# A change to a kernel

A Trainium2 kernel in raw Bass. Each change is traced through the code before it is run; then its result is given, and at the end why.

## The inputs

From the reference program:

~~~python
D_MODEL = 1024
BATCH = 1
SEQ = 512
DEPTH = 1
DEC_BATCH = 8
DEC_SEQ = 8
PAST_LEN = 1024
PAGE_SIZE = 128
GLA_HEADS = 4
GLA_DK = 64
GLA_DV = 128
GLA_GATE_RANK = 16
GLA_TAU = 16.0
GLA_CHUNK = 64
NSA_HEADS = 8
NSA_KV_HEADS = 2
NSA_GROUP = NSA_HEADS // NSA_KV_HEADS
NSA_HD = 64
CMP_LEN = 32
CMP_STRIDE = 16
SEL_BLOCK = 64
N_SEL = 8
WINDOW = 512
NSA_QBLOCK = 128
N_EXPERTS = 32
TOP_K = 4
D_EXPERT = 1024
SWIGLU_LIMIT = 7.0
SWIGLU_ALPHA = 1.702
MOE_BLOCK = 128
RMS_EPS = 1e-6
NEG_INF = -1e30
FORCE_SCORE = 1e4
GLA_QK_WIDTH = GLA_HEADS * GLA_DK
GLA_WIDTH = GLA_HEADS * GLA_DV
NSA_WIDTH = NSA_HEADS * NSA_HD
NSA_KV_WIDTH = 2 * NSA_KV_HEADS * NSA_HD
IN_SPLITS = (GLA_QK_WIDTH, GLA_QK_WIDTH, GLA_WIDTH, GLA_WIDTH, GLA_GATE_RANK,
             NSA_WIDTH, NSA_KV_WIDTH, NSA_KV_WIDTH, NSA_KV_WIDTH, 3 * NSA_HEADS)
D_IN = sum(IN_SPLITS)
MIX_WIDTH = GLA_WIDTH + NSA_WIDTH
kernel_name = "hymba_gla_nsa_moe_adaln_step"
~~~

The reference program's inputs, by name, type and shape:

~~~text
x_prompt: float32 [1, 512, 1024]
x_sample: float32 [8, 8, 1024]
c_prompt: float32 [1, 1024]
c_sample: float32 [8, 1024]
cache_cmp: float32 [1, 80, 128, 2, 2, 64]
cache_sel: float32 [1, 80, 128, 2, 2, 64]
state_win: float32 [1, 8, 512, 2, 2, 64]
state_gla: float32 [1, 8, 4, 64, 128]
page_table: int32 [8, 8]
w_ada: float32 [1, 1024, 6144]
b_ada: float32 [1, 6144]
g_mix: float32 [1, 1024]
g_ffn: float32 [1, 1024]
w_in: float32 [1, 1024, 2856]
w_a2: float32 [1, 16, 256]
b_a: float32 [1, 256]
g_gla: float32 [1, 128]
phi_pe: float32 [1, 2, 32, 64]
phi_w: float32 [1, 2, 2048, 64]
w_out: float32 [1, 1024, 1024]
w_router: float32 [1, 1024, 32]
b_router: float32 [1, 32]
w_gate: float32 [1, 32, 1024, 1024]
b_gate: float32 [1, 32, 1024]
w_up: float32 [1, 32, 1024, 1024]
b_up: float32 [1, 32, 1024]
w_down: float32 [1, 32, 1024, 1024]
b_down: float32 [1, 32, 1024]
g_final: float32 [1024]
~~~

## The kernel

This version passes the check below. Parts that the changes do not touch are left out, as marked.

~~~python
from contextlib import ExitStack
import numpy as np
import concourse.bass as bass
from concourse import mybir
F32 = mybir.dt.float32
F32R = mybir.dt.float32r
BF16 = mybir.dt.bfloat16
I32 = mybir.dt.int32
U32 = mybir.dt.uint32
ALU = mybir.AluOpType
ACT = mybir.ActivationFunctionType
AX = mybir.AxisListType
P = 128
D = 1024
KT = D // P
SEQ = 512
NSEQ, TS = 8, 8
# ... lines 18 to 20 left out
ST = NT - 1
# ... lines 22 to 24 left out
NE, TOPK, DE = 32, 4, 1024
# ... lines 26 to 30 left out
ARENA = 53200
# ... lines 32 to 37 left out
DIN = C_NG + 3 * KVH * GRP
# ... lines 39 to 82 left out
class Core:
    def __init__(self, nc, ctx, io):
        self.nc, self.ctx, self.io = nc, ctx, io
        self.arena_at = (nc.sbuf_base + 31) // 32 * 32
        self.arena = ctx.enter_context(nc.sbuf_tensor("arena", [P, ARENA], F32))
# ... lines 88 to 90 left out
    def sem(self, name, carry=False):
        s = self.nc.alloc_semaphore(name=name)
        (self.carried if carry else self.sems).append(s)
        return s
# ... lines 95 to 103 left out
    def take(self, words):
        at = self.top
        self.top += (words + 7) // 8 * 8
        return self.arena[:, at:at + words]
# ... lines 108 to 111 left out
    def __init__(self, core, at, end, tensor=None):
        self.tensor, self.at, self.end = core.arena if tensor is None else tensor, at, end
    def take(self, words):
        at = self.at
        self.at += (words + 7) // 8 * 8
        assert self.at <= self.end, (self.at, self.end)
        return self.tensor[:, at:at + words]
def linker(engine, sem, count=None):
    count = [0] if count is None else count
    def link(ins):
        count[0] += 1
        ins.then_inc(sem, 1)
        engine.wait_ge(sem, count[0])
    return link
# ... lines 126 to 137 left out
    own = Stack(core, core.z0, core.z0 + 2 * KT * CW)
    core.e1, core.e2, core.cum, core.kend = (own.take(2 * NTOK).rearrange("p (j n) -> p j n", j=2) for _ in range(4))
    core.dec = own.take(32).rearrange("p (j c) -> p j c", j=2)
    core.z_gla = own.at
def project(core):
    nc, io, ps = core.nc, core.io, core.psum
# ... lines 144 to 147 left out
    own = Stack(core, core.z0, ARENA)
    CH = KT * CW
# ... lines 150 to 189 left out
    s_const, s_c, s_x, s_b, s_g = (core.sem(n) for n in ("const_in", "c_in", "x_in", "b_ada_in", "g_mix_in"))
# ... lines 191 to 207 left out
    s_l, s_lg, s_cum, s_df = (core.sem(n) for n in ("softplus", "log_gate", "cum_ready", "to_end"))
    s_sig, s_gr, s_gate = (core.sem(n) for n in ("r_sigmoid", "r_gated", "gate_ready"))
    s_dve, s_act = core.sem("dve_p1"), core.sem("act_p1")
    core.s_const = s_const
    core.mod_d = nc.dram_tensor("modulation", [9, 6 * D], F32).ap()
    core.s_modout = core.sem("mod_out", carry=True)
    core.phi = core.arena[:, 0:2 * GAPS * P].rearrange("p (c l n) -> p c l n", c=2, l=GAPS)
    core.s_phi = core.sem("phi_in", carry=True)
    def loads_of(c):
        return c // 3 + (0 if c % 3 == 0 else 1)
    with nc.Block() as block:
# ... lines 219 to 359 left out
        def _(dve):
# ... lines 361 to 422 left out
            def upper(n):
# ... lines 424 to 618 left out
def gla(core):
    nc, io, ps = core.nc, core.io, core.psum
    proj, feat, mix = core.proj, core.feat, core.mix
    ident = core.const("ident")
    own = Stack(core, core.z_gla, core.z1 - 2 * DV - NSEQ * 2 * DV)
    CH = SEQ // CHUNK
# ... lines 625 to 627 left out
    kt = own.take(NT * 256).rearrange("p (t n) -> p t n", t=NT)
# ... lines 629 to 645 left out
    s_atp, s_att, s_u, s_s, s_o = (core.sem(n) for n in ("att_ps", "att_ready", "upd_ps", "state_ready", "o_ps"))
    s_kb, s_ub, s_dec, s_sb = (core.sem(n) for n in ("kb_ready", "updb_ps", "stateb_decayed", "stateb_ready"))
    s_osb, s_sq, s_ssq = (core.sem(n) for n in ("o_copied", "o_squared", "o_sumsq"))
    s_dve, s_act = core.sem("dve_p2"), core.sem("act_p2")
    core.s_kvout = core.sem("kv_stored", carry=True)
    core.n_kvout = 0
# ... lines 652 to 654 left out
    PAIRS = [(0, 2 * P), (2 * P, 2 * P), (SEQ, NTOK - SEQ)]
    def qk_ps(p, k):
        bank, at, n = (2 * p + k, 0, PAIRS[p][1]) if p < 2 else (7, 128 * k, PAIRS[p][1])
# ... lines 658 to 662 left out
    def att_at(t, e):
        bank, i = (e + 2 * (t // 2), t % 2) if t < ST else (4 + e, 0)
        n = TILES[t][1]
        return ps[0:n, bank, 256 * i:256 * i + 2 * n].rearrange("p (j n) -> p j n", j=2)
    def kt_at(t):
        bank, i = (6 + t // 2, t % 2) if t < ST else (4, 0)
        return ps[0:TILES[t][1], bank, 256 * i:256 * i + 256]
    def update_at(c):
        bank = (6 if c < CH // 2 else 0) + c % 2
        i = c % (CH // 2) // 2
        return ps[:, bank, 256 * i:256 * i + 256].rearrange("p (j v) -> p j v", j=2)
    def update_b_at(b):
        bank = (6 if b < NSEQ // 2 else 0) + b % (NSEQ // 2) // 2
        return ps[:, bank, 256 * (b % 2):256 * (b % 2) + 256].rearrange("p (j v) -> p j v", j=2)
    def out_at(t, e):
        bank, i = (2 + 2 * (t // 2) + e, t % 2) if t < ST else (4 + e, 0)
        return ps[0:TILES[t][1], bank, 256 * i:256 * i + 256].rearrange("p (j v) -> p j v", j=2)
    half = [slice(0, 64), slice(64, 128)]
    with nc.Block() as block:
# ... lines 682 to 868 left out
        def _(dve):
# ... lines 870 to 949 left out
            for i in range(2):
                bank = (6, 0)[i]
# ... lines 952 to 961 left out
    own = Stack(core, 0, core.z_consts)
    own.take(2 * GAPS * P)
    early = own.take(SLOTS // 2 * 512).rearrange("p (u n) -> p u n", u=SLOTS // 2)
    core.pages = [early[:, i, :] for i in range(SLOTS // 2)]
    core.pe_in = own.take(P)
    core.page_no = own.take(64).bitcast(I32)
    core.r4 = own.take(2 * GH * NT).rearrange("p (a t h) -> p a t h", a=2, t=NT)
    core.keep(core.s_phi)
    core.s_pageno = core.sem("page_numbers_in", carry=True)
    core.s_page = [[core.sem(f"page_in{i}_{u}", carry=True) for u in range(2)] for i in range(SLOTS)]
# ... lines 972 to 980 left out
    own = Stack(core, GQF * NTOK + 2 * SEQ // P * 256, GAF * NTOK, flat)
    core.identb, core.identx, core.causalx = (own.take(P // 2).bitcast(BF16) for _ in range(3))
    core.kzc = own.take(KVH * NCMP_P)
    own = Stack(core, GAF * NTOK + 2 * P, NF * NTOK, flat)
    core.maskb = own.take((P + 256 + 8 + 8 * NCMP_P) // 2).bitcast(BF16)
    core.qs = core.mix[:, ST, 512:1024].rearrange("p (b n) -> p b n", b=NSEQ)
def compress(core):
    nc, io, ps = core.nc, core.io, core.psum
    proj, ident = core.proj, core.const("ident")
    own = Stack(core, core.z0, core.z1)
    NB = NCMP_S
    core.kc = own.take((NSEQ + 1) * NB).rearrange("p (s n) -> p s n", n=NB)
    core.vc = own.take((NSEQ + 1) * P).rearrange("p (s n) -> p s n", n=P)
    kc, vc = core.kc, core.vc
    core.z_att = own.at
    phi, pe_in = core.phi, core.pe_in
    late = own.take(SLOTS // 2 * 512).rearrange("p (u n) -> p u n", u=SLOTS // 2)
    core.pages = pages = core.pages + [late[:, i, :] for i in range(SLOTS // 2)]
# ... lines 999 to 1003 left out
    whole = own.take(2 * 2 * 296).rearrange("p (u c n) -> p u c n", u=2, c=2)
# ... lines 1005 to 1012 left out
    s_acc, s_part, s_whole, s_kc, s_vt = (core.sem(n) for n in ("sums_ps", "other_half_moved", "halves_added", "kc_ready", "vT_ready"))
# ... lines 1014 to 1035 left out
    s_norm, s_sq, s_ssq, s_ln, s_rs = (core.sem(n) for n in ("gla_normed", "gla_squared", "gla_sumsq", "gla_log", "gla_rstd"))
    r4, mix = core.r4, core.mix
    sq = own.take(2 * 512).rearrange("p (t d) -> p t d", t=2)
    with nc.Block() as block:
# ... lines 1040 to 1104 left out
        def _(act):
# ... lines 1106 to 1116 left out
            def finish(half):
                for c, dst in enumerate((kc, vT)):
# ... lines 1119 to 1125 left out
                    if half == 0:
                        act.activation(dst[:, NSEQ, 0:NCMP_P], whole[:, 0, c, SUB_P:SUB_P + NCMP_P], ACT.Identity,
                                       bias=pe_bias).then_inc(s_vt if c else s_kc, 1)
# ... lines 1129 to 1210 left out
    core.z_past = core.z1 - 4 * PAST // PAGE * 256 - 64
    top = Stack(core, core.z_past, core.z1)
    core.table = top.take(64).bitcast(I32)
    core.sel = top.take(4 * PAST // PAGE * 256).rearrange("p (u k n) -> p u k n", u=4, k=PAST // PAGE)
    core.win = core.proj[:, 0:ST, 0:SEQ // P * 256].rearrange("p u (k n) -> p u k n", k=SEQ // P)
    core.s_table = core.sem("table2_in", carry=True)
    more = core.feat.rearrange("p i n -> p (i n)")[:, GQF * NTOK:GQF * NTOK + 2 * SEQ // P * 256]
    core.more_win = more.rearrange("p (u k n) -> p u k n", u=2, k=SEQ // P)
    core.s_sel = [core.sem(f"sel_in{i}", carry=True) for i in range(HELD)]
    core.s_win = [core.sem(f"old_win_in{i}", carry=True) for i in range(HELD)]
# ... lines 1221 to 1238 left out
def prompt_attention(core):
    nc, io, ps = core.nc, core.io, core.psum
    proj, feat, mix, ident, kc, vc = core.proj, core.feat, core.mix, core.const("ident"), core.kc, core.vc
    past_buffers(core)
    own = Stack(core, core.z_att, core.z_past)
    core.gates = own.take(NT * 24).rearrange("p (t n) -> p t n", t=NT)
    core.z_samp = own.at
# ... lines 1246 to 1257 left out
    SC = HD ** -0.5
# ... lines 1259 to 1267 left out
    s_dve = core.sem("dve_p4")
# ... lines 1269 to 1283 left out
    with nc.Block() as block:
# ... lines 1285 to 1300 left out
        def _(act):
# ... lines 1302 to 1305 left out
            def exp_cmp(u):
                act.wait_ge(s_mc, u + 1)
                for h in range(KVH):
                    last = act.activation(pc[:, u % 2, h, :], ps[:, BACK, CMP + h * NCMP_P:CMP + (h + 1) * NCMP_P], ACT.Exp,
                                          scale=SC, bias=mx[:, u % 2, h:h + 1], accum_out=su[:, u % 2, h:h + 1])
                last.then_inc(s_pc, 1)
            def exps(u, b):
                nk = keys_of(u)
                act.wait_ge(s_m[b], u + 1)
                for h in range(KVH):
                    i = 2 + 2 * b + h
                    last = act.activation(pp[:, u % 2, b, h, 0:nk], ps[:, 2 * b + h, 0:nk], ACT.Exp, scale=SC,
                                          bias=mx[:, u % 2, i:i + 1], accum_out=su[:, u % 2, i:i + 1])
# ... lines 1319 to 1487 left out
def sample_attention(core):
    nc, io, ps = core.nc, core.io, core.psum
    proj, feat, mix, ident, kc, vc = core.proj, core.feat, core.mix, core.const("ident"), core.kc, core.vc
    gates, identb, maskb = core.gates, core.identb, core.maskb
    own = Stack(core, core.z_samp, core.z1 - 4 * PAST // PAGE * 256 - 64)
    low = Stack(core, 0, core.z_consts)
    s_vin, s_win = core.s_sel, core.s_win
    NP, R = PAST // PAGE, NSEQ * TS
    NWT = SEQ // P
    NKS, NKW = PAST + R, SEQ + R
    NU, SC = NSEQ // 2, HD ** -0.5
# ... lines 1499 to 1512 left out
    core.nsa_d = nsa_d = nc.dram_tensor("nsa_rows", [KVH, GRP, NSEQ, TS, HD], F32).ap()
# ... lines 1514 to 1516 left out
    core.wout0, core.wout1, core.y0 = output_buffers(core)
    wout0, wout1, y0 = core.wout0, core.wout1, core.y0
    core.s_right = [core.sem(f"w_out_right_in{a}", carry=True) for a in range(2)]
# ... lines 1520 to 1532 left out
    s_ms, s_mw, s_es, s_ew = (core.sem(n) for n in ("sel_max", "win_max", "sel_exp", "win_exp"))
    s_pv, s_res = (core.sem(n) for n in ("pv_ps", "res_ready"))
    core.s_rout = s_rout = [core.sem(f"res_out{u}", carry=True) for u in range(2)]
    s_wo, s_turned, s_kept, s_yp, s_y = (core.sem(n) for n in (
        "w_out_left_in", "mix_turned_ps", "mix_turned", "y_left_ps", "y_left"))
    s_dve = core.sem("dve_p5")
# ... lines 1539 to 1552 left out
    with nc.Block() as block:
# ... lines 1554 to 1589 left out
        def _(act):
# ... lines 1591 to 1612 left out
            for i in range(NU):
                last = act.activation(pc[:, i, 0:NCMP_S], ps[:, O, CMP + i * NCMP_S:CMP + (i + 1) * NCMP_S], ACT.Exp, scale=SC,
                                      bias=mxc[:, i:i + 1], accum_out=suc[:, i:i + 1])
# ... lines 1616 to 1864 left out
    own = Stack(core, 0, words, core.named("routing", core.z_consts - words, words))
    core.xg = own.take(D)
    core.row_of, core.weight_of = own.take(NSLOT).bitcast(I32), own.take(NSLOT)
    core.tokens, core.none = own.take(1).bitcast(I32), own.take(1).bitcast(I32)
    core.blocks = own.take(NSLOT + 5).bitcast(I32)
    core.eye, core.unit = own.take(P), own.take(1)
    core.s_xg = core.sem("rows_gathered", carry=True)
# ... lines 1872 to 1877 left out
    over, one4, first, oidx, at_over = core.over, core.one4, core.first, core.oidx, core.at_over
# ... lines 1879 to 1888 left out
def gather_rows(core, pool):
    pool.indirect_dma_start(core.xg, None, core.h2_d, bass.IndirectOffsetOnAxis(ap=core.tokens.bitcast(U32), axis=0),
                            bounds_check=NTOK - 1, oob_is_err=False).then_inc(core.s_xg, 16)
def output_and_router(core):
    nc, io, ps = core.nc, core.io, core.psum
    x, mix, ident = core.x, core.mix, core.const("ident")
    routing_tables(core)
    own = Stack(core, core.pf, core.z1)
    core.gate2 = own.take(2 * D).rearrange("p (w n) -> p w n", w=2)
    core.z_moe = own.at
    own.take(KT * NTOK + KT * D)
    hole = [core.pf + 2 * D + i * DIN + 512 for i in range(3)]
# ... lines 1901 to 1903 left out
    core.w, core.mats, core.s_w = expert_weights(core)
    late = Stack(core, core.z_late, ARENA - N_SPLIT)
    core.at_row = at_row = late.take(NT * TOPK * P).rearrange("p (t j r) -> p t j r", t=NT, j=TOPK)
    core.at_over = at_over = late.take(NT * TOPK * 2 * OVER).rearrange("p (t j w k) -> p t j w k", t=NT, j=TOPK, w=2)
    core.tabf = late.take(NSLOT)
    core.oh = oh = late.take(NT * TOPK * NE).rearrange("p (t j e) -> p t j e", t=NT, j=TOPK)
    core.starts = late.take(NT * TOPK * NE).rearrange("p (t j e) -> p t j e", t=NT, j=TOPK)
    core.wn, core.over, core.one4, core.first, core.oidx = (
        late.take(NT * TOPK).rearrange("p (t j) -> p t j", t=NT) for _ in range(5))
    core.ostart, core.token, core.slots = late.take(NE), late.take(NT), late.take(OVER)
    wn, over, ostart = core.wn, core.over, core.ostart
    own.end = core.z_late
    wt = own.take(NT * TOPK).rearrange("p (t j) -> p t j", t=NT)
# ... lines 1917 to 1919 left out
    own = Stack(core, late.at, core.z1 - 2 * PAST // PAGE * 256)
    ex_out = [core.arena[:, hole[0] + 512:hole[0] + 512 + D], own.take(D)]
    ex_ffn = [core.arena[:, at:at + 2 * D].rearrange("p (v n) -> p v n", v=2) for at in hole[1:3]]
# ... lines 1923 to 1931 left out
    cnt, nover, oend, ones = (own.take(NE) for _ in range(4))
# ... lines 1933 to 1936 left out
    ek = own.take(NSLOT + 5)
    dummy = own.take(1)
# ... lines 1939 to 1947 stand in the diff
    upper.take(NTOK)
    THREE = 3 * NE
    expw = upper.take(NT * 3 * NE).rearrange("p (t a e) -> p t a e", t=NT, a=3)
    bdown = upper.take(D)
# ... lines 1952 to 1965 stand in the diff
    s_took = core.sem("ranks_read")
    s_half, s_back = core.sem("w_out_rest_in"), core.sem("nsa_in")
# ... lines 1968 to 1972 left out
    core.s_begun = core.sem("begin_out", carry=True)
    with nc.Block() as block:
        @block.sync
        def _(sp):
            sp.dma_start(wr, io["w_router"].rearrange("a (p k) n -> (a p) k n", k=KT)).then_inc(s_rt, 16)
            sp.dma_start(br, io["b_router"].to_broadcast([P, NE])).then_inc(s_rt, 16)
# ... lines 1979 to 1986 left out
            sp.dma_start(ex_out[0], core.mod_d[0:1, 2 * D:3 * D].to_broadcast([P, D])).then_inc(s_exp[0], 16)
            load_x(0)
            sp.dma_start(gffn, io["g_ffn"].to_broadcast([P, D])).then_inc(s_w, 16)
            sp.dma_start(ex_ffn[0].rearrange("p v n -> p (v n)"), core.mod_d[0:1, 3 * D:5 * D].to_broadcast([P, 2 * D])
# ... lines 1991 to 1993 left out
            for s in range(NSEQ):
                rows = slice(TS * s, TS * s + TS)
                sp.dma_start(ex_out[1][rows, :], core.mod_d[1 + s:2 + s, 2 * D:3 * D].to_broadcast([TS, D])).then_inc(s_exps, 16)
                sp.dma_start(ex_ffn[1][rows].rearrange("p v n -> p (v n)"),
                             core.mod_d[1 + s:2 + s, 3 * D:5 * D].to_broadcast([TS, 2 * D])).then_inc(s_exps, 16)
            for t, (t0, n) in enumerate(TILES):
                sp.wait_ge(s_h, t + 1)
                sp.dma_start(core.h2_d[t0:t0 + n, :], h2[0:n, t % 2, :]).then_inc(s_h2o[t % 2], 16)
# ... lines 2002 to 2009 stand in the diff
                        sp.dma_start(gate2[TS * s:TS * s + TS, 1, :], core.mod_d[1 + s:2 + s, 5 * D:6 * D].to_broadcast([TS, D])
# ... lines 2011 to 2017 stand in the diff
                sp.wait_ge(s_h2o[u], 16 * ((NT + 1 - u) // 2))
# ... lines 2019 to 2037 stand in the diff
            pool.wait_ge(s_first, 3)
# ... lines 2039 to 2045 stand in the diff
                v = src.rearrange("s (p k) -> s k p", k=KT)
                for kt in range(KT):
                    last = pe.transpose(ps[:, bank + kt // 4, (kt % 4) * n:(kt % 4) * n + n], v[:, kt, :], ident[0:n, 0:n])
                return last
            def turn_samples():
# ... lines 2051 to 2054 left out
                last.then_inc(s_mt, 1)
            def project_out(t):
                n = TILES[t][1]
                if t == ST:
                    pe.wait_ge(s_mta, 1)
                    pe.wait_ge(s_mtd, 1)
                    pe.wait_ge(s_res, 1)
                for kt in range(KT):
# ... lines 2063 to 2067 left out
                    else:
                        for c, w in enumerate((wout0[kt], right)):
                            last = pe.matmul(ps[64 * c:64 * c + 64, 4, :], mixST[:, kt, :], w, start=(kt == 0), stop=(kt == KT - 1))
                last.then_inc(s_yp, 1)
            def turn_rows(t):
                n = TILES[t][1]
                pe.wait_ge(s_h, t + 1)
                to_feature_major(h2[0:n, t % 2, :], n, 0).then_inc(s_htp, 1)
            def route(t):
                t0, n = TILES[t]
                pe.wait_ge(s_ht, t + 1)
                pe.wait_ge(s_rt, 32)
                if t >= 1:
                    pe.wait_ge(s_lg, t)
# ... lines 2082 to 2084 left out
                last.then_inc(s_lp, 1)
            def ranks(t):
                m = TILES[t][1] if t < NT else P
                if t < NT:
                    pe.wait_ge(s_ohr, t + 1)
                if t == 0:
                    pe.wait_ge(s_wb, 1)
# ... lines 2092 to 2099 left out
                last.then_inc(s_rk, 1)
# ... lines 2101 to 2156 left out
        def _(act):
# ... lines 2158 to 2174 left out
            for t, (t0, n) in enumerate(TILES):
# ... lines 2176 to 2182 left out
                link(act.activation(stat[0:n, NT + t:NT + t + 1], stat[0:n, t:t + 1], ACT.Ln,
                                    scale=1.0 / D, bias=core.const("eps")[0:n, :]))
                act.activation(stat[0:n, NT + t:NT + t + 1], stat[0:n, NT + t:NT + t + 1], ACT.Exp,
                               scale=-0.5).then_inc(s_rs, 1)
# ... lines 2187 to 2196 left out
            def begin_read(t):
                t0, n = TILES[t]
                bank = 4 - 4 * (t % 2)
# ... lines 2200 to 2219 left out
        def _(dve):
            link = linker(dve, s_dve)
            link(dve.memset(ones, 1.0))
            dve.tensor_copy(beforeb, core.const("before"))
# ... lines 2224 to 2286 left out
            for t, (t0, n) in enumerate(TILES):
# ... lines 2288 to 2320 left out
                if t == 3:
                    dve.wait_ge(s_bs, 1)
                    low = slice(2 * NE, THREE)
                    dve.tensor_tensor(bsplit[low, :].bitcast(F32R), bdown[low, :], bsplit[low, :], ALU.subtract).then_inc(s_bs, 1)
# ... lines 2325 to 2332 left out
            dve.wait_ge(s_tb, 1)
            write_table(core, dve, link, 0, NE, 6).then_inc(s_tab, 1)
            dve.wait_ge(s_rk, NT + 1)
# ... lines 2336 to 2339 left out
            link(dve.tensor_tensor_scan(oend, ones, nover, 0.0, ALU.mult, ALU.add))
            link(dve.tensor_tensor(ostart, oend, nover, ALU.subtract))
# ... lines 2342 to 2349 left out
LIMIT, ALPHA = 7.0, 1.702
def is_zero(n):
    return isinstance(n, int) and n == 0
# ... lines 2353 to 2357 left out
    core.moe = Stack(core, 0, words, core.named("expert_buffers", core.z_moe, words))
# ... lines 2359 to 2363 left out
def load_quarter(core, sp, e, m, q, place):
    sp.dma_start(core.w[:, place, :, :],
                 core.mats[m][bass.ds(e, 1), :, q * QK:(q + 1) * QK, :].rearrange("e p k n -> (e p) k n")
                 ).then_inc(core.s_w[place], 16)
RING_Q = 4
def experts(core):
# ... lines 2370 to 2377 left out
    def own(name, words):
        start = at[0]
        at[0] += (words + 7) // 8 * 8
        assert at[0] <= core.z_late
# ... lines 2382 to 2389 stand in the diff
    last_row, last_weight = own("last_block_rows", 1).bitcast(I32), own("last_block_weights", 1)
# ... lines 2391 to 2403 stand in the diff
    dve_count = [0]
    x, gate2, iota, eps = core.x, core.gate2, core.const("iota_p"), core.const("eps")
    f = Stack(core, core.z_late, ARENA - N_SPLIT).take(NT * D).rearrange("p (t d) -> p t d", t=NT)
# ... lines 2407 to 2409 left out
    BANK = {ST: GB, 0: UB, 1: TB, 2: DB, 3: GB}
    s_f = [core.sem(f"sums_in{t}") for t in range(NT)]
    s_gf, s_hot, s_last, s_read = (core.sem(n) for n in (
        "g_final_in", "last_rows_marked", "last_rows_ps", "last_rows_read"))
    s_x, s_rms, s_o, s_out, s_act = (core.sem(n) for n in (
# ... lines 2415 to 2422 stand in the diff
        quarter = j + (0 if prev is None else 8)
        number = j if prev is None else first_of(prev) + j
# ... lines 2425 to 2428 left out
    with nc.Block() as block:
        @block.sync
# ... lines 2431 to 2464 stand in the diff
                step(k, k - 1)
            e = expert(nb1)
            quarters(2, e, nb1, 0)
            sp.wait_ge(s_yo, 16 * nb1)
# ... lines 2469 to 2471 left out
            sp.wait_ge(s_xtp, nb)
            sp.dma_start(gfin, io["g_final"].unsqueeze(0).to_broadcast([P, D])).then_inc(s_gf, 16)
            for i, t in enumerate(FINAL):
# ... lines 2475 to 2480 left out
        def _(pool):
            nb, nb1, nb2, nb3 = used_blocks(pool)
            def take_waits(sem, n):
                if not is_zero(n):
                    pool.wait_ge(sem, n)
                pool.tensor_tensor(sums[s_sum.index(sem)], one, one, ALU.add).then_inc(sem, 1)
            def gather(k):
                pool.wait_ge(s_xg, 16 * k)
                pool.tensor_tensor(tokens, core.row_of[:, bass.ds(k, 1)], none, ALU.add).then_inc(s_tok, 1)
                pool.wait_ge(s_tok, k)
                pool.wait_ge(s_xtp, k)
                take_waits(s_sum[0], k - 1)
                gather_rows(core, pool)
            def take_row(n, done):
                if not is_zero(done):
                    pool.wait_ge(s_yo, 16 * done)
                pool.tensor_tensor(row_out, core.row_of[:, bass.ds(done, 1)], none, ALU.add).then_inc(s_rowo, 1)
                pool.tensor_tensor(weight_out, core.weight_of[:, bass.ds(done, 1)], none.bitcast(F32), ALU.add).then_inc(s_rowo, 1)
            def add_rows(n, done):
                pool.wait_ge(s_rowo, 2 * n)
                pool.wait_ge(s_y, n)
                take_waits(s_sum[1], done)
                pool.indirect_dma_start(core.ffn_d, bass.IndirectOffsetOnAxis(ap=row_out.bitcast(U32), axis=0), y, None,
                                        bounds_check=NTOK - 1, oob_is_err=False, compute_op=ALU.add).then_inc(s_yo, 16)
# ... lines 2505 to 2508 left out
            pool.wait_ge(s_tab, 1)
# ... lines 2510 to 2513 left out
            pool.tensor_tensor(last_row, core.row_of[:, bass.ds(nb1, 1)], none, ALU.add).then_inc(s_lastrow, 1)
            pool.tensor_tensor(last_weight, core.weight_of[:, bass.ds(nb1, 1)], none.bitcast(F32), ALU.add).then_inc(s_lastrow, 1)
            for n, done in ((nb2, nb3), (nb1, nb2)):
                take_row(n, done)
# ... lines 2518 to 2528 stand in the diff
                    pe.wait_ge(s_rest, before + q + 1)
                    for i in range(QK):
                        kt = QK * q + i
                        hi = [high[:, j % RING_Q, i, c * 512:(c + 1) * 512] for c in range(2)]
                        lo = [rest[:, j % RING_Q, i, c * 512:(c + 1) * 512] for c in range(2)]
                        terms = [(xs[0], hi[0], 0), (xs[0], hi[1], 1), (xs[0], lo[0], 0), (xs[0], lo[1], 1),
# ... lines 2535 to 2541 stand in the diff
                v = src.rearrange("s (p k) -> s k p", k=KT)
                for kt in range(KT):
                    last = pe.transpose(ps[:, TB + kt // 4, (kt % 4) * P:(kt % 4 + 1) * P], v[:, kt, :], ident)
                last.then_inc(sem, 1)
            def gate(k, before):
                pe.wait_ge(s_xt, k + 1)
# ... lines 2548 to 2555 stand in the diff
            def turn_rows(k, first=False):
                pe.wait_ge(s_xg, 16 * (k + 1))
                if not first:
                    pe.wait_ge(s_at, k - 1)
                elif k == 1:
                    pe.wait_ge(s_xt, 1)
                turn(xg, s_xtp)
            def turn_act(k):
                pe.wait_ge(s_a, k)
                pe.wait_ge(s_xt, k + 1)
                turn(u, s_atp)
            def down(n, done, before, last=False):
                pe.wait_ge(s_at, n)
                if is_zero(done):
                    pe.wait_ge(s_tab, 1)
                else:
                    pe.wait_ge(s_y, done)
                product(2, (ah, al), DB, before, range(2))
                if last:
                    pe.wait_ge(s_a, nb)
                    turn(u, s_atp)
                product(2, (ah, al), DB, before, range(2, 4))
            def overflow():
                pe.wait_ge(s_over, 1)
                for t, (t0, n) in enumerate(TILES):
                    for j in range(TOPK):
                        last = pe.matmul(ps[:, DB, 0:2 * OVER], core.at_row[0:n, t, j, :],
# ... lines 2583 to 2589 stand in the diff
            up(0, 4)
            turn_rows(1, first=True)
            overflow()
            def step(k, prev, last=False):
                gate(k, first_of(prev))
                turn_act(k)
                up(k, first_of(prev) + 4)
                if not last:
                    turn_rows(k + 1)
                down(k, prev, first_of(prev) + 8, last)
# ... lines 2600 to 2604 left out
            product(2, (xh, xl), GB, first_of(nb1))
# ... lines 2606 to 2617 left out
            pe.wait_ge(s_y, nb)
# ... lines 2619 to 2625 left out
        def _(act):
            def high_part(j, prev):
                v, quarter, number = landed(j, prev)
                act.wait_ge(s_w[quarter % LANDING], 16 * (quarter // LANDING + 1) + (0 if prev is None else 32 * prev))
                if not (prev is None and j < RING_Q):
                    act.wait_ge(s_used, number - (RING_Q - 1))
# ... lines 2632 to 2634 left out
            def rows_T(k):
                act.wait_ge(s_xtp, k + 1)
                rounded(xh, s_xh)
            def acts_T(k):
                act.wait_ge(s_atp, k)
                rounded(ah, s_ah)
# ... lines 2641 to 2648 stand in the diff
                act.activation(last_y, ps[:, GB:GB + 2, :].rearrange("p b n -> p (b n)"), ACT.Copy, scale=last_weight
                               ).then_inc(s_y, 1)
            def weigh(n, done, used):
                act.wait_ge(s_used, used)
                act.wait_ge(s_rowo, 2 * n)
                if not is_zero(done):
                    act.wait_ge(s_yo, 16 * done)
                act.activation(y, ps[:, DB:DB + 2, :].rearrange("p b n -> p (b n)"), ACT.Copy, scale=weight_out
                               ).then_inc(s_y, 1)
# ... lines 2658 to 2670 left out
            def step(k, prev, last=False):
                for j in range(4, 8):
                    high_part(j, prev)
                sigmoid(k)
                acts_T(k)
                for j in range(8, 12):
                    high_part(j, prev)
# ... lines 2678 to 2680 left out
                if last:
                    act.wait_ge(s_atp, nb)
# ... lines 2683 to 2685 left out
                weigh(k, prev, first_of(prev) + 12)
# ... lines 2687 to 2692 left out
            link = linker(act, s_act)
            link(act.activation(row, one, ACT.Sqrt))
            for i, t in enumerate(FINAL):
                n = TILES[t][1]
                act.wait_ge(s_x, i + 1)
                link(act.activation(junk[0:n, :], x[0:n, t, :], ACT.Square, accum_out=stat[0:n, t:t + 1]))
                act.activation(stat[0:n, NT + t:NT + t + 1], stat[0:n, t:t + 1], ACT.Sqrt, scale=1.0 / D, bias=eps[0:n, :]
# ... lines 2700 to 2706 stand in the diff
                dve.tensor_tensor(rest[:, j % RING_Q].bitcast(F32R), v, high[:, j % RING_Q], ALU.subtract).then_inc(s_rest, 1)
            def rest_T(hi, lo, sem, n, out):
                dve.wait_ge(sem, n)
                dve.tensor_tensor(lo.bitcast(F32R), ps[:, TB:TB + 2, :].rearrange("p b n -> p (b n)"), hi, ALU.subtract).then_inc(out, 1)
            def read_gate(k, used):
# ... lines 2712 to 2732 stand in the diff
                rest_part(j, None)
            nb, nb1, nb2, _ = used_blocks(dve)
            rest_part(6, None)
            read_gate(0, 4)
            place_overflow(core, dve, linker(dve, s_dve, dve_count)).then_inc(s_over, 1)
            rest_part(7, None)
            rest_part(0, 0)
# ... lines 2740 to 2745 stand in the diff
            def step(k, prev, last=False):
                at = first_of(prev)
                for j in range(4, 7):
                    rest_part(j, prev)
                read_gate(k, at + 4)
                if is_zero(prev):
                    dve.wait_ge(s_ob, 1)
# ... lines 2753 to 2760 stand in the diff
                if not last:
                    rest_T(xh, xl, s_xh, k + 2, s_xt)
                rest_part(0, k)
                if last:
                    rest_T(xh, xl, s_ah, nb, s_at)
                for j in range(1, 4):
                    rest_part(j, k)
# ... lines 2768 to 2771 left out
            link = linker(dve, s_dve, dve_count)
# ... lines 2773 to 2794 left out
            for t, (t0, n) in enumerate(TILES):
# ... lines 2796 to 2798 left out
            for i, t in enumerate(FINAL):
# ... lines 2800 to 2806 left out
INPUTS = ["x_prompt", "x_sample", "c_prompt", "c_sample", "cache_cmp", "cache_sel", "state_win", "state_gla",
          "page_table", "w_ada", "b_ada", "g_mix", "g_ffn", "w_in", "w_a2", "b_a", "g_gla", "phi_pe", "phi_w", "w_out",
          "w_router", "b_router", "w_gate", "b_gate", "w_up", "b_up", "w_down", "b_down", "g_final"]
# ... lines 2810 to 2846 left out
~~~

## The check

Each version is built for the chip and then run in the instruction-level simulator with its race detector on. The run must end, and the outputs must be finite and agree with the reference within bounds. A version can fail by a data race, a semaphore race, a deadlock, NaN or inf, wrong values, a read of memory that it has not written, or a refusal by the build. The simulator fills memory that was never written with NaN and refuses most reads of bytes that still belong to an earlier tile. The race detector takes semaphore waits and drains, with what follows from them, as order. Queue order serves between TensorE's matmuls and transposes, except in the row-tile case below; on another engine it does not order a compute instruction's write after an earlier compute instruction's read, whatever the distance. It also counts as data races, when nothing orders them, two engines on one PSUM bank and 32-partition quadrant, reads included; two matmuls from different row tiles of one tiling mode into one bank and quadrant; and two Pool instructions in which different Q7 cores both read or both write the same 16 partitions, the cores being counted from each operand's start partition. A wait on an engine's compute instruction covers its earlier compute instructions. Most reads of SBUF or PSUM bytes last written under another tensor's name are refused, padding included.

## Change 1, to the kernel above

~~~diff
--- before.py
+++ after.py
@@ -1939,9 +1939,6 @@
     placed = Stack(core, core.z1, core.z1 + NT * D)
     at_exp = placed.take(NT * TOPK * 2 * NE).rearrange("p (t j w e) -> p t j w e", t=NT, j=TOPK, w=2)
     upper = Stack(core, core.z1 + NT * D + ST * 512, ARENA)
-    BQ = D * NE // P
-    b32 = core.arena[:, hole[0]:hole[0] + 2 * BQ]
-    bparts = upper.take(3 * 2 * BQ // 2).bitcast(BF16).rearrange("p (a n) -> p a n", a=3)
     bsplit = core.named("down_bias_split", upper.at, D)[:, 0:D]
     upper.take(D)
     expwT = core.named("expert_weights_turned", upper.at, NTOK)[:, 0:NTOK]
@@ -1952,14 +1949,13 @@
     begin = [gffn, junk, h2[:, 1, :], gffn, h2[:, 0, :]]
     core.h2_d = nc.dram_tensor("h2_rows", [NTOK, D], F32).ap()
     core.ffn_d = nc.dram_tensor("ffn_rows", [NTOK, D], F32).ap()
-    core.bias_d = nc.dram_tensor("bias_parts", [NE, D // BQ, 3, 2, BQ], BF16).ap()
-    (s_w, s_wo, s_b, s_rt, s_exps, s_exd, s_mt, s_mta, s_mtd, s_yp, s_res, s_rs, s_h, s_hd, s_hd1, s_htp, s_ht, s_lp,
-     s_lg, s_nv, s_ew, s_ohr, s_rk, s_place, s_tb, s_tab, s_bp, s_bo, s_wb, s_bd) = (core.sem(n) for n in (
-         "g_ffn_in", "w_out_in", "biases_in", "router_in", "sample_mod_in", "scales_ready", "mixT_ps",
+    (s_w, s_wo, s_rt, s_exps, s_exd, s_mt, s_mta, s_mtd, s_yp, s_res, s_rs, s_h, s_hd, s_hd1, s_htp, s_ht, s_lp,
+     s_lg, s_nv, s_ew, s_ohr, s_rk, s_place, s_tb, s_tab, s_wb, s_bd) = (core.sem(n) for n in (
+         "g_ffn_in", "w_out_in", "router_in", "sample_mod_in", "scales_ready", "mixT_ps",
          "mixT_by_act", "mixT_by_dve", "y_ps", "residual", "rstd2_ready", "h2_ready", "h2_out0", "h2_out1", "h2T_ps",
          "h2T_ready", "logits_ps", "logits_ready", "neg_max", "weights_exp", "chosen", "ranks_ps", "placed",
-         "table_ps", "table_ready", "bias_parts", "bias_out", "bf16_consts", "down_bias_in"))
-    s_dve, s_act, s_pool = core.sem("dve_p6"), core.sem("act_p6"), core.sem("pool_p6")
+         "table_ps", "table_ready", "bf16_consts", "down_bias_in"))
+    s_dve, s_act = core.sem("dve_p6"), core.sem("act_p6")
     s_x, s_first = [core.sem(f"x_again_in{t}") for t in range(NT)], core.sem("first_rows_ready")
     s_exp, s_gate2 = [core.sem(f"prompt_mod_in{i}") for i in range(2)], core.sem("ffn_gates_in")
     s_h2o = [s_hd, s_hd1]
@@ -2002,8 +1998,6 @@
                 if t == 0:
                     for i in range(3):
                         sp.dma_start(bdown[NE * i:NE * i + NE, :], io["b_down"][0]).then_inc(s_bd, 16)
-                    for i, name in enumerate(("b_gate", "b_up")):
-                        sp.dma_start(b32[:, i * BQ:(i + 1) * BQ], io[name][0].rearrange("e (q n) -> (e q) n", n=BQ)).then_inc(s_b, 16)
                 if t == 1:
                     sp.dma_start(gate2[:, 0, :], core.mod_d[0:1, 5 * D:6 * D].to_broadcast([P, D])).then_inc(s_gate2, 16)
                     for s in range(NSEQ):
@@ -2011,7 +2005,6 @@
                                      ).then_inc(s_gate2, 16)
                 if t == ST:
                     sp.wait_ge(s_yp, NT)
-                    sp.wait_ge(s_bp, 1)
                     for i in range(LANDING):
                         load_quarter(core, sp, 0, i // 4, i % 4, i)
             for u in range(2):
@@ -2019,19 +2012,8 @@
             sp.wait_ge(s_gate2, 16 * (1 + NSEQ))
         @block.gpsimd
         def _(pool):
-            link = linker(pool, s_pool)
             pool.memset(core.none, 0).then_inc(s_first, 1)
             pool.memset(core.xg, 0.0).then_inc(s_first, 1)
-            pool.wait_ge(s_b, 32)
-            for a in range(3):
-                if a < 2:
-                    link(pool.tensor_copy(bparts[:, a, :], b32))
-                    link(pool.tensor_tensor(b32, b32, bparts[:, a, :], ALU.subtract))
-                else:
-                    pool.tensor_copy(bparts[:, a, :], b32).then_inc(s_bp, 1)
-            pool.wait_ge(s_bp, 1)
-            pool.dma_start(core.bias_d.rearrange("e q a m n -> (e q) (a m n)"), bparts.rearrange("p a n -> p (a n)")
-                           ).then_inc(s_bo, 16)
             pool.wait_ge(s_first, 2)
             pool.wait_ge(s_tab, 1)
             pool.tensor_tensor(core.tokens, core.row_of[:, 0:1], core.none, ALU.add).then_inc(s_first, 1)
@@ -2039,7 +2021,6 @@
             for u in range(2):
                 pool.wait_ge(s_h2o[u], 16 * ((NT + 1 - u) // 2))
             gather_rows(core, pool)
-            pool.wait_ge(s_bo, 16)
         @block.tensor
         def _(pe):
             def to_feature_major(src, n, bank):
@@ -2382,8 +2363,7 @@
         return core.named(name, start, words)[:, 0:words]
     ident, one = core.eye, core.unit
     w, s_w = core.w, core.s_w
-    bias = own("block_biases", 512 // 2).bitcast(BF16)
-    ones = own("bias_ones", P // 2).bitcast(BF16)
+    seven = own("limit", 2)
     xg, tokens, none = core.xg, core.tokens, core.none
     sums = [own(f"wait_taken{i}", 1) for i in range(2)]
     row_out, weight_out = own("block_rows", 1).bitcast(I32), own("block_weights", 1)
@@ -2391,13 +2371,14 @@
     g, u, s, y = (own(name, D) for name in ("gates", "ups", "sigmoids", "weighed"))
     GB, UB, DB, TB = 0, 2, 4, 6
     s_bias = [core.sem(f"bias_in{i}") for i in range(2)]
+    s_seven, s_part, s_room, s_clip = core.sem("limit_ready"), core.sem("gate_times_sigmoid"), core.sem("gate_room"), core.sem("up_clipped")
     s_high, s_rest, s_used = (core.sem(n) for n in ("quarters_rounded", "quarters_split", "quarters_used"))
     s_xg = core.s_xg
-    s_ones, s_rowo, s_xtp, s_xh, s_xt = (core.sem(n) for n in (
-        "ones_ready", "weights_taken", "xT_ps", "xT_rounded", "xT_split"))
+    s_rowo, s_xtp, s_xh, s_xt = (core.sem(n) for n in (
+        "weights_taken", "xT_ps", "xT_rounded", "xT_split"))
     s_g, s_u, s_sig, s_a, s_atp, s_ah, s_at = (core.sem(n) for n in (
         "gate_read", "up_read", "sigmoid", "act_ready", "aT_ps", "aT_rounded", "aT_split"))
-    s_y, s_yo, s_t = core.sem("down_read"), core.sem("rows_added"), core.sem("swiglu_part")
+    s_y, s_yo = core.sem("down_read"), core.sem("rows_added")
     s_tok = core.sem("tokens_taken")
     s_ob, s_tab, s_dve = core.sem("overflow_ps"), core.sem("overflow_table"), core.sem("dve_p7")
     s_over = core.sem("overflow_placed")
@@ -2415,8 +2396,6 @@
         "x_final", "root_mean_square", "out_ready", "out_stored", "act_p7"))
     s_lastrow = core.sem("last_block_taken")
     s_sum = [core.sem("gather_allowed"), core.sem("add_allowed")]
-    def bias_row(m, c):
-        return 64 * m + 32 * c
     def first_of(prev):
         return 8 + 12 * prev
     def landed(j, prev):
@@ -2431,34 +2410,28 @@
         def _(sp):
             def expert(k):
                 return sp.value_load(blocks[0:1, bass.ds(k, 1)], min_val=0, max_val=NE - 1)
-            def biases(m, e, used):
-                if used is not None:
-                    sp.wait_ge(s_used, used)
-                for c in range(2):
-                    r0 = bias_row(m, c)
-                    sp.dma_start(bias[r0:r0 + 3, :].rearrange("a (q n) -> a q n", q=2),
-                                 core.bias_d[bass.ds(e, 1), 2 * c:2 * c + 2, :, m, :].rearrange("e q a n -> (e a) q n")
-                                 ).then_inc(s_bias[m], 16)
-            def quarters(m, e, prev, c):
-                for q in range(4):
+            def load_biases(m, e):
+                sp.dma_start((g, u)[m], core.io[("b_gate", "b_up")[m]][0][bass.ds(e, 1), :].to_broadcast([P, D])
+                             ).then_inc(s_bias[m], 16)
+            def quarters(m, e, prev, c, some=range(4)):
+                for q in some:
                     sp.wait_ge(s_rest, 12 * prev + c + q + 9 - LANDING)
                     load_quarter(core, sp, e, m, q, (8 + c + q) % LANDING)
             e = expert(0)
-            biases(0, e, None)
-            biases(1, e, None)
             for q in range(2, 4):
                 sp.wait_ge(s_rest, q - 1)
                 load_quarter(core, sp, e, 1, q, q - 2)
+                load_biases(q - 2, e)
             def step(k, prev):
-                free = 1 if is_zero(prev) else 12 * prev
                 e = expert(k)
-                biases(0, e, free)
-                biases(1, e, free)
                 quarters(0, e, prev, 0)
-                e = expert(k)
-                quarters(1, e, prev, 4)
-                e = expert(prev)
-                quarters(2, e, prev, 8)
+                quarters(1, e, prev, 4, range(1))
+                sp.wait_ge(s_a, k)
+                load_biases(0, e)
+                quarters(1, e, prev, 4, range(1, 4))
+                quarters(2, expert(prev), prev, 8)
+                sp.wait_ge(s_atp, k)
+                load_biases(1, e)
             nb, nb1 = used_blocks(sp, 2)
             step(1, 0)
             with sp.Fori(2, nb) as k:
@@ -2518,11 +2491,6 @@
                 add_rows(n, done)
         @block.tensor
         def _(pe):
-            def start_with_bias(m, n, bank):
-                pe.wait_ge(s_bias[m], 32 * n)
-                for c in range(2):
-                    r0 = bias_row(m, c)
-                    pe.matmul(ps[:, bank + c, :], ones[r0:r0 + 3, :], bias[r0:r0 + 3, :], start=True, stop=False)
             def product(m, xs, bank, before, some=range(4)):
                 for q in some:
                     j = 4 * m + q
@@ -2535,7 +2503,7 @@
                                  (xs[1], hi[0], 0), (xs[1], hi[1], 1)]
                         for x, wt, c in terms:
                             last = pe.matmul(ps[:, bank + c, :], x[:, kt * P:(kt + 1) * P].bitcast(F32R), wt.bitcast(F32R),
-                                             start=(m == 2 and kt == 0 and x is xs[0] and wt is hi[c]),
+                                             start=(kt == 0 and x is xs[0] and wt is hi[c]),
                                              stop=(kt == KT - 1 and x is xs[1]))
                     last.then_inc(s_used, 1)
             def turn(src, sem):
@@ -2548,8 +2516,6 @@
                 if not is_zero(k):
                     pe.wait_ge(s_g, k)
                     pe.wait_ge(s_u, k)
-                start_with_bias(0, k + 1, GB)
-                start_with_bias(1, k + 1, UB)
                 product(0, (xh, xl), GB, before)
             def up(k, before):
                 product(1, (xh, xl), UB, before)
@@ -2583,7 +2549,6 @@
                                          core.at_over[0:n, t, j].rearrange("p w k -> p (w k)"),
                                          start=(t == 0 and j == 0), stop=(t == NT - 1 and j == TOPK - 1))
                 last.then_inc(s_ob, 1)
-            pe.wait_ge(s_ones, 1)
             turn_rows(0, first=True)
             nb, nb1, nb2, _ = used_blocks(pe)
             gate(0, 0)
@@ -2641,8 +2606,11 @@
             def sigmoid(k):
                 act.wait_ge(s_g, k + 1)
                 if is_zero(k):
+                    act.wait_ge(s_seven, 1)
                     act.wait_ge(core.s_begun, 16 * ST)
-                act.activation(s, g, ACT.Sigmoid, scale=ALPHA).then_inc(s_sig, 1)
+                act.activation(s, g, ACT.Relu, scale=-1.0, bias=seven[:, 0:1]).then_inc(s_room, 1)
+                act.wait_ge(s_room, k + 1)
+                act.activation(s, s, ACT.Sigmoid, scale=-ALPHA, bias=seven[:, 1:2]).then_inc(s_sig, 1)
             def weigh_last():
                 act.wait_ge(s_used, first_of(nb1) + 4)
                 act.wait_ge(s_lastrow, 2)
@@ -2700,7 +2668,8 @@
                                ).then_inc(s_rms, 1)
         @block.vector
         def _(dve):
-            dve.memset(ones, 1.0).then_inc(s_ones, 1)
+            dve.memset(seven[:, 0:1], LIMIT)
+            dve.memset(seven[:, 1:2], LIMIT * ALPHA).then_inc(s_seven, 1)
             def rest_part(j, prev):
                 v, _, number = landed(j, prev)
                 dve.wait_ge(s_high, number + 1)
@@ -2712,21 +2681,21 @@
                 dve.wait_ge(s_used, used)
                 if is_zero(k):
                     dve.wait_ge(core.s_begun, 16 * ST)
-                else:
-                    dve.wait_ge(s_a, k)
-                dve.tensor_scalar(g, ps[:, GB:GB + 2, :].rearrange("p b n -> p (b n)"), LIMIT, None, ALU.min).then_inc(s_g, 1)
+                dve.wait_ge(s_bias[0], 16 * (k + 1))
+                dve.tensor_tensor(g, ps[:, GB:GB + 2, :].rearrange("p b n -> p (b n)"), g, ALU.add).then_inc(s_g, 1)
+            def gated(k):
+                dve.wait_ge(s_sig, k + 1)
+                dve.scalar_tensor_tensor(g, g, LIMIT, s, ALU.min, ALU.mult).then_inc(s_part, 1)
             def read_up(k, used):
                 dve.wait_ge(s_used, used)
-                if not is_zero(k):
-                    dve.wait_ge(s_atp, k)
-                dve.tensor_scalar(u, ps[:, UB:UB + 2, :].rearrange("p b n -> p (b n)"), -LIMIT, LIMIT, ALU.max, ALU.min
-                                  ).then_inc(s_u, 1)
+                dve.wait_ge(s_bias[1], 16 * (k + 1))
+                dve.tensor_tensor(u, ps[:, UB:UB + 2, :].rearrange("p b n -> p (b n)"), u, ALU.add).then_inc(s_u, 1)
             def activate(k):
                 dve.wait_ge(s_u, k + 1)
-                dve.scalar_tensor_tensor(u, u, 1.0, g, ALU.add, ALU.mult).then_inc(s_t, 1)
-                dve.wait_ge(s_t, k + 1)
-                dve.wait_ge(s_sig, k + 1)
-                dve.tensor_tensor(u, u, s, ALU.mult).then_inc(s_a, 1)
+                dve.tensor_scalar(u, u, -LIMIT, LIMIT, ALU.max, ALU.min).then_inc(s_clip, 1)
+                dve.wait_ge(s_clip, k + 1)
+                dve.wait_ge(s_part, k + 1)
+                dve.scalar_tensor_tensor(u, u, 1.0, g, ALU.add, ALU.mult).then_inc(s_a, 1)
             rest_part(0, None)
             rest_T(xh, xl, s_xh, 1, s_xt)
             for j in range(1, 6):
@@ -2740,6 +2709,7 @@
             read_up(0, 8)
             rest_T(xh, xl, s_xh, 2, s_xt)
             rest_part(1, 0)
+            gated(0)
             activate(0)
             for j in range(2, 4):
                 rest_part(j, 0)
@@ -2753,8 +2723,10 @@
                     write_table(core, dve, linker(dve, s_dve, dve_count), NE, NSLOT, DB).then_inc(s_tab, 1)
                 rest_part(7, prev)
                 rest_T(ah, al, s_ah, k, s_at)
-                for j in range(8, 11):
+                for j in range(8, 10):
                     rest_part(j, prev)
+                gated(k)
+                rest_part(10, prev)
                 read_up(k, at + 8)
                 activate(k)
                 rest_part(11, prev)
~~~

### Trace

1. Hunks in order.
   - Router phase: `b32`, `bparts`, `bias_d`, `s_b`, `s_bp`, `s_bo` and the Pool split are removed. `bsplit` and the rest of `upper` move down 768 words.
   - SP in that phase: the two bias loads and `sp.wait_ge(s_bp, 1)` go.
   - Experts: `bias` (256 words) and `ones` (64) go, `seven` (8) comes, so `g, u, s, y` start 312 words lower. New semaphores are `s_seven, s_part, s_room, s_clip`.
   - SP: `load_biases` sends a broadcast bias row into `g` or `u`. `step` gains waits on `s_a` and `s_atp`.
   - PE: the bias matmuls go, and `start` now holds for every m.
   - ACT: `sigmoid` becomes Relu then Sigmoid.
   - DVE: `read_gate` and `read_up` add PSUM onto the prefilled buffer. `gated` is new, `activate` changes, and `rest_part(10)` moves after `gated`.

2. Arithmetic. Relu gives r = max(7 - g, 0). The second activation gives sigmoid(-1.702 r + 11.914), which is sigmoid(1.702 min(g, 7)). `gated` gives min(g, 7)·s, and `activate` gives (clip(u) + 1) times that. The values match the removed form. Each new VectorE instruction has at most one PSUM input, so the operands are legal.

3. PSUM start flags. Terms begin `(xs[0], hi[0], 0), (xs[0], hi[1], 1)`, so at kt = 0 both banks get a start before any accumulation. For `down`, kt = 0 occurs only in `range(2)`. Bank reuse for k ≥ 1 is held by `pe.wait_ge(s_g, k)` and `pe.wait_ge(s_u, k)` in `gate`, which precedes `up`. Nothing is overwritten early.

4. Deadlock, first trip k = 1, prev = 0. The initial loads wait `s_rest` 1 and 2, so LANDING is 6. Quarters 0..3 wait `s_rest` 3..6 and quarter 4 waits 7. Then SP waits `s_a >= 1`. Before `activate(0)`, DVE needs parts 0 and 1 of this step, which are already loaded, and `s_bias[1] >= 16`, loaded at the start. After `s_a`, SP sends the gate bias (count 32), then quarters 5..7 on `s_rest` 8..10 and quarters 8..11 on 11..14. Count 14 is part 5, which is loaded. `s_atp >= 1` needs `gate(1)` and `turn_act(1)`, whose inputs are loaded. The wait closes.

5. Middle trip k = 2, prev = 1. Quarter 4 waits `s_rest >= 12 + 4 + 3 = 19`, which is part 10 of the step before. DVE does `rest_part(10, prev)` before `read_up(1, 20)` and `activate(1)`, so it is reached before `s_a >= 2`. After `activate(1)` come part 11 and parts 0..3, all sent before that SP wait. `gated(1)` needs `s_sig >= 2`, which needs `read_gate(1)`, earlier on DVE. No cycle is found. For the last step, `load_biases` runs only for k up to nb - 1, and counts 16(k + 1) match.

6. Steady-state reuse of `g`: SP writes the next row only after `s_a >= k`. That covers `gated` and, through `s_sig`, the ACT read. For `u`: the PE transpose must have finished, by `sp.wait_ge(s_atp, k)`. For `s`: Relu(k) waits `s_g >= k + 1`, issued after `gated(k - 1)`, and a wait on an engine's compute instruction covers its earlier compute instructions. Each bias semaphore has one DMA in flight at a time.

7. `seven`: both memsets are DVE, the second increments `s_seven`, and ACT waits it before use. Relu to Sigmoid in place is held by `s_room`. These reads follow writes under the same name.

8. Does the moved `upper` stack land on live data? The freed 768 words were the old `bparts`; `bdown` loads remain at t == 0. The producers of `bsplit` and `expwT` are partly left out, and the printed lines show no conflict.

9. First fill of `g` and `u`. Previously the first write of `g` was DVE's `read_gate(0)`, after `dve.wait_ge(core.s_begun, 16 * ST)`, and `u` followed it on DVE. `s` is likewise held by `act.wait_ge(core.s_begun, 16 * ST)`. The semaphore is `core.sem("begin_out", carry=True)`, so those stores can still be in flight when the expert block starts. Their sources are `begin = [gffn, junk, h2[:, 1, :], gffn, h2[:, 0, :]]`. A gate on the first write of `g` and `s` makes sense where those writes fall on bytes that the stores still read.

10. Now the first writer of `g` is SP: `sp.wait_ge(s_rest, q - 1)`, `load_quarter`, then `load_biases(q - 2, e)`. Does `s_rest >= 1` imply `s_begun`? It comes from `rest_part(0, None)`, which waits only `s_high`. The ACT side waits `s_w`, with its last lines left out, and `sigmoid(0)`, which waits `s_begun`, comes later than the first high parts. The SP body is printed from its `def`, and no `s_begun` wait is in it. The remaining wait in `read_gate(0)` stands after the DMA has written.

11. Can queue order save it? The Trainium skill's DMA page says that DMAs are not ordered by queue and that the completion semaphore is the order available. The stores are not issued in the printed SP body of the router phase. So the bias DMA into `g` (and `u`) has no printed order after the stores' reads.

12. Do the bytes overlap? The addresses of `gffn`, `junk` and `h2` are left out. New `g` covers offsets 56 to 1080 from the start of `seven`. Offsets 0 to 368 were formerly written without the gate, so only the later part of `g`, and `u`, are in doubt. The two `s_begun` waits guard this run of buffers. An overlap limited to `s` and `y` would leave the change safe, as ACT's wait still covers them.

13. Weighing: values, start flags, deadlock and steady-state reuse all close. The open place is the ungated first fill of `g` and `u`, a write after a read by the `begin_out` stores. It would be met at the start of the expert block and reported as a data race, if the bytes are shared as the former gate suggests. The forecast is a data race, with real uncertainty over the unseen addresses.

Verdict before the run: it fails with a data race (chance of passing: 42 in 100).

### Result

The version failed with a data race.

~~~text
RaceCondition: Single-core race (core 0)
WRITE(gates_8008) without proper synchronization with prior op READ(arena) that updates begin_out to 48, but this WRITE only waited on begin_out >= 0 since its last clear or decrement (5 increments before that are not counted). Both are SDMA packets (numbered per (queue, engine) ring, over the whole run, in the order their producers registered them): prior is packets on HWDGE queue of Activation (qActDynamicHW) engines 0,1,2,3,4,5,6,7,8,9,10,11,12,13,14,15 (#3 on engine 0); current is packets on HWDGE queue of SP (qSPDynamicHW) engines 0,1,2,3,4,5,6,7,8,9,10,11,12,13,14,15 (#231 on engine 0):  [cut]
Prior Instruction I-7612 : ACT DMACopy wait:S[begin_read]>=4 out=[dt.float32@ffn_rows_set+393216:[[1024, 128], [1, 1024]]] in=[dt.float32@arena_set+23232:[[53200, 128], [1, 1024]]] queue=qActDynamicHW mode=Copy oob_is_err=True cce_op=AluOpType.bypass single_packet=False ant_dge_precooked=True  update:S[begin_out]+=16
Current Instruction I-8040 :  SP DMACopy out=[dt.float32@gates_8008_set:[[1024, 128], [1, 1024]], R64[SP_bcreg0_lo:SP_bcreg0_hi]] in=[dt.float32@in_b_gate_set:R[SP_tmp_8038][[0, 128], [1, 1024]], R64[SP_bcreg0_lo:SP_bcreg0_hi]] queue=qSPDynamicHW mode=Copy oob_is_err=True cce_op=AluOpType.bypass single_packet=False ant_dge_precooked=True  update:S[bias_in0]+=16
~~~

## Trying a fix

Steps 9 to 12 found this fault. The store `I-7612` reads `arena` from word 23232 on ACT's DMA queue, taking `begin_out` to 48; `I-8040`, the first `load_biases(0, e)` on SP, writes `gates_8008` after no counted wait on it. SP needs the `16 * ST` wait before filling `g` or `u`.

~~~diff
--- before.py
+++ after.py
@@ -2422,4 +2422,5 @@
                 sp.wait_ge(s_rest, q - 1)
                 load_quarter(core, sp, e, 1, q, q - 2)
+                sp.wait_ge(core.s_begun, 16 * ST)
                 load_biases(q - 2, e)
             def step(k, prev):
~~~

Both first fills now follow the count that DVE and ACT already use, and later fills inherit it in SP order. The stores were issued before this block and need nothing from SP here, so no cycle appears. No buffer or count changes. The risks are that `16 * ST` does not cover every store that shares `u`, whose address is not printed, or that a second fault was hidden by the first. Chance of passing: 84 in 100.

The patched version passed the check.

The run confirms that the wait closes the race; the patched version was not run on a chip. The patch cures the fault and gives up overlap: both bias loads and the second `load_quarter` stand behind the stores. Its second pass through the wait adds nothing. That "The stores were issued before this block" is likely, since the lines that issue them are left out. Whether `u` needed the wait is untested.

## Why change 1 failed

The rule is on the Trainium skill's DMA page: across rings, the ordering that a kernel author has is the completion semaphore, on whose full count the issuing engine waits before it issues the dependent DMA; here that wait could also have been passed on to SP through a later semaphore. The stores and the bias loads use different queues, so not even the order that one ring gives a later write after an earlier read applies. Before the change, `dve.wait_ge(core.s_begun, 16 * ST)` protected the first write of `g`, and `u` followed on DVE. On a chip the load could overwrite rows still being stored, so `ffn_rows` could start from bias values; not run.

The trace in hindsight. The forecast was right. Steps 9 to 11 decided it: the old gate on `s_begun`, the new SP writer without it, and no order between these DMAs. Step 5 says "`read_up(1, 20)`", but in `step(1, 0)` `at` is 8, so `at + 8` gives `read_up(1, 16)`; its no-cycle conclusion is unaffected. Step 10 says that the wait left in `read_gate(0)` "stands after the DMA has written", but it stands before `dve.wait_ge(s_bias[0], 16 * (k + 1))`, so the DMA need not have written by then; the point that it does not hold the DMA is unaffected. Step 11 says too broadly that DMAs "are not ordered by queue": within one ring a later write does follow an earlier read, but here the queues differ. The counts 312, 768, 19 and 56 to 1080 hold on recount. Step 12 says too broadly that offsets 0 to 368 were formerly written without the gate: `last_row` and `last_weight`, then at 352 to 368, are written after `pool.wait_ge(s_tab, 1)`, which follows the `s_begun` wait of `read_gate(0)` on DVE. That puts a little more of `g` in doubt and leaves the forecast as it is. Step 12 left the overlap open for want of addresses; the message settles it for `g`. For `u` it stays open. Step 8 also rested on left-out lines. The trace named no second fault, and the patched version showed none.

To carry over. When a change prefills a buffer by DMA that a compute engine used to write first, list the waits before that old first write, carried semaphores from an earlier phase included, and check that each one that protects the buffer's bytes is still ordered before the load, by a wait on the issuing engine or by a semaphore raised after such a wait elsewhere.
